# A change to a kernel

A Trainium2 kernel in Tile. Each change is traced through the code before it is run; then its result is given, and at the end why.

## The inputs

From the reference program:

~~~python
D_MODEL = 1024
BATCH = 1
SEQ = 256
DEPTH = 1
CTX_LEN = 256
GRID_W = 64
EXPAND = 2
D_INNER = EXPAND * D_MODEL
D_FOURIER = D_INNER // 4
FOURIER_GROUP = 64
N_FOURIER_GROUPS = D_FOURIER // FOURIER_GROUP
D_SSD = D_INNER - D_FOURIER
SSD_HEAD_DIM = 64
N_SSD_HEADS = D_SSD // SSD_HEAD_DIM
N_BC_GROUPS = 4
HEADS_PER_GROUP = N_SSD_HEADS // N_BC_GROUPS
D_STATE = 128
CONV_K = 3
CONV_CH = D_SSD + 2 * N_BC_GROUPS * D_STATE
CHUNK = 128
D_PROJ = 2 * D_FOURIER + D_SSD + CONV_CH + 2 * N_SSD_HEADS
PROJ_SPLITS = (D_FOURIER, 2 * D_FOURIER, 2 * D_FOURIER + D_SSD, 2 * D_FOURIER + D_SSD + CONV_CH)
EPS = 1e-6
DEPTH_2 = 2
ATTN_BLOCK = 128
ROPE_BASE = 10000.0
RMS_EPS = 1e-6
DIFF_HEADS = 4
DIFF_HEAD_DIM = 64
NA_HEADS = 8
NA_HEAD_DIM = 64
NA_WIN_ROWS_MAX = 8
NA_WIN_COLS = 16
MLA_HEADS = 8
MLA_Q_RANK = 256
MLA_KV_RANK = 128
MLA_NOPE_DIM = 64
MLA_ROPE_DIM = 32
MLA_V_DIM = 64
RET_HEADS = 4
RET_QK_DIM = 64
RET_V_DIM = 128
RET_CHUNK = 128
N_EXPERTS = 16
def setup_inputs(seed=0):
    out = dict(first_inputs(seed))
    for name, value in second_inputs(seed + 1).items():
        if name != "x":
            out[name + "_2"] = value
    return out
def setup_inputs(seed=0):
    import zlib
    import numpy as np
    out = dict(_drawn_inputs(seed))
    spreads = {}
    factors = {'ctx': 7.348,
     'c_ctx': 8.0,
     'norm_w': 2.762,
     'conv_b': 5.532,
     'd_skip': 4.593,
     'ssd_norm_w': 3.82,
     'b_fourier': 8.0,
     'ada_b_2': 3.713,
     'norm_mix_2': 8.0,
     'norm_ffn_2': 7.07,
     'final_norm_2': 2.709,
     'diff_lambda_2': 4.645,
     'diff_subln_2': 8.0,
     'na_rpb_2': 8.0,
     'mla_q_norm_2': 8.0,
     'mla_kv_norm_2': 8.0}
    for name, (base, spread) in spreads.items():
        noise = np.random.default_rng([zlib.crc32(name.encode()), seed]).standard_normal(out[name].shape)
        drawn = base * np.exp(spread * noise) if base else spread * noise
        out[name] = jnp.asarray(drawn.astype(out[name].dtype))
    for name, factor in factors.items():
        out[name] = (out[name] * factor).astype(out[name].dtype)
    return out
~~~

## The kernel

This version passes the check below. Parts that the changes do not touch are left out, as marked.

~~~python
import math
from contextlib import ExitStack
import numpy as np
import concourse.bass as bass
import concourse.tile as tile
from concourse import mybir
from concourse._compat import with_exitstack
import concourse._compat as _compat
def _quiet(msg, *args, **kwargs):
    pass
_compat.warn_once_per_call_stack = _quiet
_compat.log.warn_once_per_call_stack = _quiet
try:
    import concourse.bass as _b
    _b.log.warn_once_per_call_stack = _quiet
except Exception:
    pass
F32 = mybir.dt.float32
F32R = mybir.dt.float32r
AF = mybir.ActivationFunctionType
OP = mybir.AluOpType
AX = mybir.AxisListType
PSUM = bass.MemoryType.PSUM
EPS = 1e-6
NRING = 4
NHI = 4
def _constants():
# ... lines 28 to 32 left out
    iota1 = np.tile(np.arange(1, 33, dtype=f), (128, 1))
# ... lines 34 to 77 left out
    even = np.concatenate([np.tile(c64, (2, 1)), np.tile(s64, (2, 1)), perm, na.reshape(128, 128), flip], 1)
# ... lines 79 to 95 left out
def kernel_body(ctx, tc, A, out, dbg=None):
    nc = tc.nc
    dbg = dbg or {}
    V, S, G, PE = nc.vector, nc.scalar, nc.gpsimd, nc.tensor
    def enter(stack=None, **kw):
        return (stack or ctx).enter_context(tc.tile_pool(**kw))
# ... lines 102 to 106 left out
    PS = {"turn": 0, "stack": ExitStack()}
    def banks(**n):
        PS["stack"].close()
        PS["stack"] = ExitStack()
        PS["turn"] += 1
        PS["pool"] = enter(PS["stack"], name=f"ps{PS['turn']}", bufs=1, space=PSUM, reuse_waits="tile")
        PS["n"] = n
    def ps_(tag):
        return PS["pool"].tile([128, 512], F32, name="ps_" + tag, tag=tag, bufs=PS["n"][tag])
    def psa():
        return ps_("a")
    def psb():
        return ps_("b")
    banks(a=4, b=4)
    def mm(o, l, r, start=True, stop=True, **kw):
        PE.matmul(o, l, r, start=start, stop=stop, **kw)
    flip_eng = [0]
    def evac(o, i):
        flip_eng[0] ^= 1
        if flip_eng[0]:
            S.activation(o, i, AF.Copy)
        else:
            V.tensor_copy(o, i)
    def affine(o, i, scale, shift):
        flip_eng[0] ^= 1
        if flip_eng[0]:
            S.activation(o, i, AF.Identity, bias=shift, scale=scale)
        else:
            V.tensor_scalar(o, i, scale, shift, op0=OP.mult, op1=OP.add)
    def scaled(o, i, scale):
        flip_eng[0] ^= 1
        if flip_eng[0]:
            S.activation(o, i, AF.Copy, scale=scale)
        else:
            V.tensor_scalar(o, i, scale, None, op0=OP.mult)
    def dump(name, ap):
        if name in dbg:
            S.dma_start(dbg[name], ap)
    def bcast(ap, shape):
        return ap.to_broadcast(shape)
    def load_w(src, parts, k0=0, k=8):
        n = sum(m for _, m in parts)
        w = ring.tile([128, 2048], F32, name="w", tag="w")
        wv = w[:, :k * n].rearrange("p (k n) -> p k n", k=k)
        sv = src.rearrange("(k p) n -> p k n", p=128)[:, k0:k0 + k]
        o = 0
        for c0, m in parts:
            nc.sync.dma_start(wv[:, :, o:o + m], sv[:, :, c0:c0 + m])
            o += m
        return wv
    flip_lo = [0]
    hi_tags = ["wi", "wh"]
    def split(wv):
        k, n = wv.shape[1], wv.shape[2]
        hi_tags.append(hi_tags.pop(0))
        t = hring.tile([128, 2, 1024], F32R, name="wh", tag=hi_tags[0])
        hv, lo = (t[:, i, :k * n].rearrange("p (k n) -> p k n", k=k) for i in range(2))
        S.activation(hv, wv, AF.Copy)
        flip_lo[0] = (flip_lo[0] + 1) % 3
        (G if flip_lo[0] == 0 else V).tensor_tensor(lo, wv, hv, op=OP.subtract)
        return hv, lo
    def mm3(o, l, r, start, stop):
        mm(o, l[0], r[0], start, False)
        mm(o, l[0], r[1], False, False)
        mm(o, l[1], r[0], False, stop)
    ALL = slice(None)
    def cut(pair, *idx):
        return [t[idx] for t in pair]
    def products(wv, outs, first=True, last=True):
        k, n = wv.shape[1], wv.shape[2]
        kh = max(1, min(k, 1024 // n))
        for k0 in range(0, k, kh):
            k1 = min(k, k0 + kh)
            part = split(wv[:, k0:k1])
            for o, f in outs:
                for i in range(k0, k1):
                    l, r = f(i, cut(part, ALL, i - k0))
                    mm3(o, l, r, first and i == 0, last and i == k - 1)
            yield
    def now(gen):
        for _ in gen:
            pass
    def as_rows(yT, c0, n, k0=0):
        return lambda k, w: (cut(w, ALL, slice(c0, c0 + 128)), cut(yT, ALL, k0 + k, n if isinstance(n, slice) else slice(0, n)))
    def as_cols(yT, t, k0=0, c=ALL):
        return lambda k, w: (cut(yT, ALL, k0 + k, slice(128 * t, 128 * t + 128)), cut(w, ALL, c))
    kb = pers.tile([128, 672], F32, name="kb")
    ident = kb[:, 0:128]
    tri = kb[:, 128:640].rearrange("p (a b) -> p a b", a=4)
    iota1 = kb[:, 640:672]
    ones = pers.tile([128, 128], F32, name="ones")
    misc = pers.tile([128, 5], F32, name="misc")
    mhalf = misc[:, 0:1]
    def tr(o, i):
        n = i.shape[0]
        PE.transpose(o, i, ident[:n, :n])
    def tr_at(o, i):
        n = i.shape[0]
        mm(o, i, ident[:n, :n])
    VC = pers.tile([128, 96], F32, name="VC")
    BC = pers.tile([128, 120], F32, name="BC")
    SC = pers.tile([128, 8, 2, 32], F32, name="SC")
    x = pers.tile([128, 2, 1024], F32, name="x")
    M1 = pers.tile([128, 24, 2], F32, name="M1")
    M2 = [pers.tile([128, 48, 2], F32, name=f"M2_{l}") for l in range(2)]
    MS = pers.tile([128, 5, 8, 2], F32, name="MS")
    def tokens(ap):
        return ap.rearrange("o (t p) d -> p (o t) d", p=128)
    hts = ExitStack()
    htp = enter(hts, name="hTp", bufs=1, side="right", reuse_waits="tile")
    hT = [htp.tile([128, 8, 512], F32R, name=f"hT{i}") for i in range(2)]
    CV = htp.tile([128, 200], F32, name="CV")
    pro = ExitStack()
    pp = enter(pro, name="pro", bufs=1, reuse_waits="tile")
    cx = pp.tile([128, 2, 1024], F32, name="cx")
    v1 = pp.tile([128, 128], F32, name="v1")
    v2 = pp.tile([128, 2, 128], F32, name="v2")
    v4 = pp.tile([128, 128], F32, name="v4")
    v5 = pp.tile([24, 256], F32, name="v5")
    def rows_in(t, r0, ap, eng=G):
        n = ap.shape[0]
        eng.dma_start(t[r0:r0 + n, :], ap)
        return r0 + n
    def conditions(i, names, engs):
        v = pp.tile([16, 128], F32, name=f"v0{i}")
# ... lines 232 to 256 left out
    VCI = {"norm_w": 0}
# ... lines 258 to 290 left out
    def vcol(name, i):
        c = VCI[name] + i
        return VC[:, c:c + 1]
    early = {}
    def ada_early(l, s, slots):
        src = A["ada_w_2"][l].rearrange("(k p) n -> p k n", p=128)
        early[l, s] = []
        for b in range(2):
            pool, tag = slots[b]
            w = pool.tile([128, 2048], F32, name="wm", tag=tag).rearrange("p (k n) -> p k n", k=4)
            nc.sync.dma_start(w, src[:, 4 * b:4 * b + 4, 512 * s:512 * s + 512])
            early[l, s].append(w)
    def in_pairs(j, n=128):
        c = 256 * (j // 2) + j % 2
        return slice(c, c + 2 * n - 1, 2)
    def ada(src, s, pair, cols, bias, between=None, bank=None, ws=None):
# ... lines 307 to 317 left out
        r = rowp.tile([128, 512], F32, name="ra", tag="r")
# ... lines 319 to 324 left out
    def ada1(s, bank=None, between=None):
        ada(w_ada, s, 0, M1, BC[:, 0:24], between, bank)
    def ada2(l, s):
        ada(A["ada_w_2"][l], s, 1, M2[l], BC[:, 24 + 48 * l:72 + 48 * l], ws=early.pop((l, s), None))
    def scale_cols(i, sc, name, off, c=slice(0, 8)):
        n = c.stop - c.start
        o = VCI[name] + off + c.start
        V.scalar_tensor_tensor(MS[:, i, c], sc[:, c], 1.0, bcast(VC[:, o:o + n, None], [128, n, 2]),
                               op0=OP.add, op1=OP.mult)
    def diag(col, h):
        t = rowp.tile([128, 512], F32, name="dg", tag="r")
        G.tensor_tensor(t.rearrange("p (a b) -> p a b", a=4), bcast(ident[:, None, :], [128, 4, 128]),
                        bcast(col[:, 4 * h:4 * h + 4, None], [128, 4, 128]), op=OP.mult)
        return t
    def gate_bcast(o, col, h):
        p = psb()
        mm(p, ones, diag(col, h))
        evac(o, p)
    powed = [None]
    def rstd(ss, n, width, q=None):
        m = sm.tile([128, n], F32, name="ms")
        V.tensor_scalar(m, ss, 1.0 / width, EPS, op0=OP.mult, op1=OP.add)
        if q is None:
            q = sm.tile([128, n], F32, name="rs")
        powed[0] = G.tensor_tensor(q, m, bcast(mhalf, [128, n]), op=OP.pow).ins
        return q
    def normed(o, src, junk=None):
        ss = sm.tile([128, 2, 2], F32, name="ss4")
# ... lines 353 to 364 left out
    def mod_T(xn, dst, i, shift, st):
        for kk in range(4):
# ... lines 367 to 371 left out
            t = rowp.tile([128, 512], F32, name="r", tag="r").rearrange("p (j n) -> p j n", j=2)
# ... lines 373 to 384 left out
        V.tensor_scalar(m, z, 0.0, None, op0=OP.max)
        V.tensor_scalar(u, z, 0.0, None, op0=OP.min)
        V.tensor_tensor(u, u, m, op=OP.subtract)
        S.activation(e, u, AF.Exp)
        V.tensor_scalar(u, e, 1.0, None, op0=OP.add)
        S.activation(l, u, AF.Ln)
        V.tensor_scalar(d, u, -1.0, None, op0=OP.add)
        V.tensor_scalar(g, d, 0.0, None, op0=OP.is_equal)
        V.tensor_tensor(d, d, g, op=OP.add)
        V.reciprocal(d, d)
        V.tensor_tensor(l, l, d, op=OP.mult)
        V.tensor_tensor(l, l, g, op=OP.add)
        V.tensor_tensor(l, l, e, op=OP.mult)
        V.tensor_tensor(m, m, l, op=OP.add)
        return m
    xn = pp.tile([128, 2, 1024], F32, name="xn")
    cn = pp.tile([128, 2, 1024], F32, name="cn")
    hf = pp.tile([128, 8, 512], F32, name="hf")
# ... lines 403 to 407 left out
    after = powed[0]
# ... lines 409 to 414 left out
    def mod_half(i):
        scale_cols(0, M1[:, 8:16, :], "norm_w", 0, slice(4 * i, 4 * i + 4))
        for k in range(4 * i, 4 * i + 4):
            t = rowp.tile([128, 512], F32, name="r", tag="r")
            for st in range(2):
                c = slice(256 * st, 256 * st + 256)
                V.tensor_scalar(t[:, c], hf[:, k, c], MS[:, 0, k, st:st + 1], M1[:, k, st:st + 1], op0=OP.mult, op1=OP.add)
            S.activation(hT[0][:, k], t, AF.Copy)
            (G if k % 2 else V).tensor_tensor(hT[1][:, k], t, hT[0][:, k], op=OP.subtract)
    def chan2(parts, n):
        ps = [psa()[:, 0:n] for j in range(2)]
        return ps, products(load_w(w_in, parts),
                            [(ps[j], as_rows(hT, 128 * j, n)) for j in range(2)])
    mod_half(0)
    started = [chan2([(256 * j, 256)], 256) for j in range(1)]
    for ps, g_ in started:
# ... lines 431 to 447 left out
    hp = sp.tile([128, 2, 48], F32, name="hp")
    dsk = sp.tile([128, 24], F32, name="dsk")
    def bc_rows(src, n):
        return bass.AP(tensor=src.tensor, offset=src.offset, ap=[[0, 128], [1, n]])
# ... lines 452 to 454 left out
    trr = sp.tile([128, 2, 128], F32R, name="trr")
    V.tensor_copy(trr, tri[:, 2:4])
    ah = [sp.tile([128, 2, 48], F32R, name=f"ah{i}") for i in range(2)]
    dt = sp.tile([128, 4, 48], F32, name="dt")
    a = sp.tile([128, 4, 48], F32, name="a")
    ea = sp.tile([128, 6, 48], F32, name="ea")
    ws = sp.tile([128, 3, 48], F32, name="ws")
    def time_steps():
# ... lines 463 to 465 left out
        r = rowp.tile([128, 512], F32, name="r", tag="r")
# ... lines 467 to 470 left out
        w7 = fp_.tile([128, 7, 192], F32, name="w7", tag="uc")
# ... lines 472 to 479 left out
    def decay_sums():
        p = psb()
        def asum(c0, mat, tile_i, d, start=True, stop=True):
            mm(p[:, c0 + 24 * d:c0 + 24 * d + 24], mat, a[:, tile_i, 24 * d:24 * d + 24], start=start, stop=stop)
        for c in range(2):
# ... lines 485 to 489 left out
        asum(144, ones, 3, 0, start=False)
# ... lines 491 to 493 left out
        asum(192, ones, 2, 1, start=False)
# ... lines 495 to 500 left out
    def heads(t, g):
        return t.rearrange("p (d g r) -> p d g r", d=2, g=4)[:, :, g, :, None]
    def conv(ps, ch, dst=None):
        acc = wk.tile([128, 512], F32, name="acc", bufs=3)
        has_ctx = dst is None
        n = 512 if has_ctx else 256
        def tap(i, j):
            c = (3 * i + j) * 20 + ch
            return CV[:, c:c + 1]
# ... lines 510 to 531 left out
    def some_ada(n):
        for _ in range(min(n, len(todo))):
            f = todo.pop(0)
            f[0](*f[1:])
    def out_part(yT, k0, nk, first):
        for h in range(2):
            w = load_w(w_out, [(512 * h, 512)], k0=k0, k=nk)
            ps = [psa() for t in range(2)]
            yield from products(w, [(ps[t], as_cols(yT, t)) for t in range(2)])
            for t in range(2):
                d = acc_o[:, t, 512 * h:512 * h + 512]
                if first:
                    evac(d, ps[t])
                else:
                    V.tensor_tensor(d, d, ps[t], op=OP.add)
    fs = ExitStack()
    fp_ = enter(fs, name="b1f", bufs=1, reuse_waits="tile")
    wdt = fp_.tile([128, 8, 48], F32, name="wdt")
    S.dma_start(wdt, w_in.rearrange("(k p) n -> p k n", p=128)[:, :, 5120:5168])
    wdh = fp_.tile([128, 8, 48], F32R, name="wdh")
    S.activation(wdh, wdt, AF.Copy)
    wdl = fp_.tile([128, 8, 48], F32R, name="wdl")
    V.tensor_tensor(wdl, wdt, wdh, op=OP.subtract)
    def fourier():
        kd = fp_.tile([128, 1280], F32, name="kd")
# ... lines 557 to 559 left out
        uT = fp_.tile([128, 4, 256], F32, name="uT")
        zT = fp_.tile([128, 4, 256], F32, name="zT")
# ... lines 562 to 568 left out
        uc = fp_.tile([128, 2, 2, 512], F32, name="uc", tag="uc")
        mT = fp_.tile([128, 4, 256], F32, name="mT")
        xf = [fp_.tile([128, 4, 256], F32R, name=f"xf{i}") for i in range(2)]
# ... lines 572 to 604 left out
    def hd(ap):
        return ap.rearrange("p (r e) -> p r e", e=64)
    def hd2(ap):
        return ap.rearrange("p d (r e) -> p d r e", e=64)
    GA = {}
    def dense_group(g):
        gp = (wa, wb)[g % 2]
        xs = gp.tile([128, 4, 384], F32, name="xs")
        Bt = gp.tile([128, 4, 128], F32, name="Bt")
        bT = gp.tile([128, 256], F32, name="bT")
        cT = gp.tile([128, 256], F32, name="cT")
        zs = gp.tile([128, 2, 384], F32, name="zs")
# ... lines 617 to 631 left out
        ps = psa()[:, 0:256]
        yield from products(load_w(w_in, [(4608 + 128 * g, 128)]), [(ps, as_rows(hT, 0, 256))])
        conv(ps, 16 + g, cT)
        ps = [psa()[:, 0:384] for t in range(2)]
# ... lines 636 to 641 left out
    def decay_group(g):
        for c in range(2):
            parts = []
            for d in range(2):
                hi_tags.append(hi_tags.pop(0))
                t = hring.tile([128, 2, 1024], F32R, name="wh", tag=hi_tags[0])
# ... lines 648 to 664 left out
    def ssd_group(g):
        xs, Bt, bT, cT, zs = GA.pop(g)
        def weighted(src, w):
            t = wk.tile([128, 2, 384], F32, name="w3")
            G.tensor_tensor(hd2(t), src, bcast(w, [128, 2, 6, 64]), op=OP.mult)
            return t
        h0 = GA["wm"].tile([128, 2, 384], F32, name="h0")
        xw = [weighted(bcast(hd(xs[:, 2 + i])[:, None], [128, 2, 6, 64]), heads(ws[:, 1 + i], g)) for i in range(2)]
        cb = GA["wm"].tile([128, 2, 2, 128], F32, name="cb")
        ps = psb()
# ... lines 675 to 679 left out
        def mask(c):
            w = wk.tile([128, 2, 384], F32, name="w3").rearrange("p a (r l) -> p (a r) l", l=128)
            for r in range(6):
                h = 6 * g + r
                S.activation(w[:, r], cb[:, c, 0], AF.Copy, scale=dt[:, c, h:h + 1])
                V.scalar_tensor_tensor(w[:, r], cb[:, c, 1], dt[:, c, 24 + h:25 + h], w[:, r], op0=OP.mult, op1=OP.add)
            V.tensor_tensor(GA["mt"][:, c], GA["mt"][:, c], w, op=OP.mult)
# ... lines 687 to 694 left out
        hs = GA["wm"].tile([128, 2, 384], F32, name="hs")
# ... lines 696 to 703 left out
        gy = GA["wm"].tile([128, 2, 384], F32, name="gy")
        ss = sm.tile([128, 2], F32, name="ssg")
        for c in range(2):
# ... lines 707 to 709 left out
            y = GA["wm"].tile([128, 2, 384], F32, name="y")
# ... lines 711 to 729 left out
        xg = [GA["wm"].tile([128, 3, 256], F32R, name=f"xg{i}") for i in range(2)]
# ... lines 731 to 739 left out
    def out_group(g):
        yield from out_part(GA.pop(g), 4 + 3 * g, 3, False)
    held = [0]
    def weave(main, other=(), rate=1.0, n_ada=0.0):
# ... lines 744 to 756 left out
    def chain(*gens):
        for g_ in gens:
            yield from g_
    def open_wm():
        fs.close()
        GA["wm"] = enter(b1, name="b1m", bufs=1, reuse_waits="tile")
        GA["mt"] = GA["wm"].tile([128, 2, 6, 128], F32, name="mt")
        yield
# ... lines 765 to 769 left out
    c_n = tcp.tile([128, 2, 1024], F32, name="c_n")
    def ctx_norm():
        nc.sync.dma_start(c_n, tokens(A["ctx_2"]))
        yield
        normed(c_n, c_n, psb)
        yield
    for g in range(3):
        prev = [out_group(g - 1)] if g else []
        more = [ctx_norm()] if g == 1 else []
# ... lines 779 to 791 left out
    def pair8(pool, tag):
        return [pool.tile([128, 8, 256], F32R, name=f"{tag}{i}", tag=f"{tag}{i}") for i in range(2)]
    def even_dense(st, eT, KV, Q, rope=None):
        def chan(i, dst, scale, rot):
            for j2 in range(2):
                ps = [psa()[:, 0:256] for j in range(2)]
                yield from products(load_w(e_in, [(512 * i + 256 * j2, 256)]),
                                    [(ps[j], as_rows(eT, 128 * j, 256)) for j in range(2)])
                for j in range(2):
# ... lines 801 to 805 left out
                    if rot:
# ... lines 807 to 809 left out
                        t = rowp.tile([128, 512], F32, name="tmp", tag="r")
# ... lines 811 to 813 left out
        def tok(i, dst):
            for j in range(2):
                ps = [psa()[:, 0:256] for t in range(2)]
                yield from products(load_w(e_in, [(512 * i + 256 * j, 256)]),
                                    [(ps[t], as_cols(eT, t)) for t in range(2)])
                for t in range(2):
                    evac(dst[:, 512 * t + 256 * j:512 * t + 256 * j + 256], ps[t])
# ... lines 821 to 831 left out
    Qc = e1.tile([128, 8, 256], F32, name="Q", tag="q1")
    KVc = e2.tile([128, 4, 1024], F32, name="KV", tag="kv1")
# ... lines 834 to 838 left out
    xr = bo.tile([128, 2, 1024], F32, name="xr")
    S.dma_start(xr, tokens(A["x"]))
    fnw = bo.tile([128, 1024], F32, name="fnw")
    S.dma_start(fnw, bc_rows(A["final_norm_w"], 1024))
    ss = sm.tile([128, 2], F32, name="ss")
    for h in range(2):
        g1t = bo.tile([128, 512], F32, name="g1t", bufs=2)
# ... lines 846 to 856 left out
    def out_proj(pool, yT, src, col, dst, gts=None):
        for h in range(2 if gts is not None else 0):
            gate_bcast(gts[:, h], col, h)
        for h in range(2):
            if gts is None:
                gt = pool.tile([128, 512], F32, name="gt")
                gate_bcast(gt, col, h)
            else:
                gt = gts[:, h]
            ps = [psa() for t in range(2)]
            for b in range(2):
                w = load_w(src, [(512 * h, 512)], k0=4 * b, k=4)
                yield from products(w, [(ps[t], as_cols(yT, t, 4 * b)) for t in range(2)], b == 0, b == 1)
            for t in range(2):
                d = dst[:, t, 512 * h:512 * h + 512]
                tmp = rowp.tile([128, 512], F32, name="tmp", tag="r")
                V.tensor_tensor(tmp, ps[t], gt, op=OP.mult)
                V.tensor_tensor(d, d, tmp, op=OP.add)
    def softmax_p(wp, ps, n, scale, name, npr=3):
        mx = sm.tile([128, 1], F32, name="mx", bufs=6)
        V.reduce_max(mx, ps[:, :n], axis=AX.X)
        nb = sm.tile([128, 1], F32, name="nb", bufs=6)
        V.tensor_scalar(nb, mx, -scale, None, op0=OP.mult)
        pr = wp.tile([128, 512], F32, name=name, tag="pr", bufs=npr)
        su = sm.tile([128, 1], F32, name="su", bufs=6)
        S.activation(pr[:, :n], ps[:, :n], AF.Exp, bias=nb, scale=scale, accum_out=su)
        return pr, su
    def transposed(wp, pr, nk):
        pt = psb()
        for i in range(nk):
            tr(pt[:, 128 * i:128 * i + 128], pr[:, 128 * i:128 * i + 128])
        o = wp.tile([128, 4, 128], F32, name="prT", bufs=2)
        evac(o[:, :nk], pt[:, :128 * nk].rearrange("p (a b) -> p a b", b=128))
        return o
    def to_T(src, dst, cols=None):
        for kk in range(4):
# ... lines 893 to 897 left out
            hi, lo = (d[:, 2 * kk:2 * kk + 2].rearrange("p a b -> p (a b)") for d in dst)
            c = None if cols is None else cols(2 * kk)
            if c is None:
                S.activation(hi, p, AF.Copy)
                V.tensor_tensor(lo, p, hi, op=OP.subtract)
# ... lines 903 to 905 left out
    RWC = tri[:, 0].rearrange("p (k n) -> p k n", k=8)
    AFF = [BC[:, 32 * s:32 * s + 32].rearrange("p (t e) -> p t e", t=2) for s in range(2)]
    RW = [tri[:, 2].rearrange("p (k n) -> p k n", k=8), RWC]
    def router_rows(l):
        nc.sync.dma_start(RW[l].rearrange("p (m i) n -> p m (i n)", i=2), A["moe_router_2"][l].rearrange("(m p i) n -> p m (i n)", p=128, i=2))
    router_rows(0)
    RWS = {}
    POS = [tri[:, 1, 32 * s:32 * s + 32].rearrange("p (t e) -> p t e", t=2) for s in range(2)]
    RSH = [tri[:, 1, 64 + 16 * s:80 + 16 * s] for s in range(2)]
    def router(l, s):
        t = rowp.tile([128, 512], F32, name="rs_", tag="r")
        G.tensor_tensor(t[:, 0:128].rearrange("p (k n) -> p k n", k=8), RW[l],
                        bcast(M2[l][:, 24:32, s, None], [128, 8, 16]), op=OP.mult)
        V.reduce_sum(t[:, 128:144], t[:, 0:128].rearrange("p (k n) -> p n k", k=8), axis=AX.X)
        p = psb()
        mm(p[:, 0:16], ones, t[:, 128:144])
        V.tensor_copy(RSH[s], p[:, 0:16])
        RWS[s] = RWC if s else RW[l]
        G.tensor_tensor(RWS[s], RW[l], bcast(MS[:, 2 + 2 * l, :, s, None], [128, 8, 16]), op=OP.mult)
    TB = {}
    QS = [misc[:, 1 + 2 * s:3 + 2 * s] for s in range(2)]
    def route(l, s, src, at="a", tag="b", jt="b"):
        TB[s] = tag
        aff, pos = AFF[s], POS[s]
        ss = sm.tile([128, 2, 2], F32, name="ss4")
        lt = ps_(at)
        for kk in range(4):
            xT = rowp.tile([128, 512], F32, name="xT", tag="r")
            p = ps_(TB[s])
            for j in range(2):
                for t in range(2):
# ... lines 937 to 941 left out
            if kk % 2 == 1:
                h = kk // 2
                junk = ps_(jt)
                for t in range(2):
                    S.activation(junk, src[:, t, 512 * h:512 * h + 512], AF.Square, accum_out=ss[:, t, h:h + 1])
# ... lines 947 to 957 left out
        st_ = sm.tile([128, 4], F32, name="st_")
# ... lines 959 to 965 left out
        aT = rowp.tile([128, 512], F32, name="aT", tag="r")[0:16].rearrange("p (a b) -> p a b", a=2)
        p = ps_(TB[s])
        for t in range(2):
            tr(p[:16, 128 * t:128 * t + 128], aff[:, t])
        m8 = sm.tile([16, 8], F32, name="m8")
# ... lines 971 to 975 left out
        sel = sm.tile([128, 2, 16], F32, name="sel", bufs=2)
        p = ps_(TB[s])
        for t in range(2):
            tr(p[:, 16 * t:16 * t + 16], aT[:, 0, 128 * t:128 * t + 128])
        V.tensor_scalar(sel, p[:, 0:32].rearrange("p (t e) -> p t e", t=2), 0.0, None, op0=OP.is_lt)
        p = ps_(TB[s])
        mm(p[:, 0:32], tri[:, 3], sel.rearrange("p t e -> p (t e)"), stop=False)
        mm(p[:, 16:32], ones, sel[:, 0], start=False)
        V.scalar_tensor_tensor(pos, p[:, 0:32].rearrange("p (t e) -> p t e", t=2), 1.0, sel, op0=OP.add, op1=OP.mult)
        yield
    def moe(l, streams, stk):
        ns = len(streams)
        nj = 4 // ns
        W = 32 * ns
        N = 1024 // nj
        mp = enter(stk, name=f"moe{l}", bufs=1, reuse_waits="tile")
        xe = {}
        def inputs(part):
            if ns == 2:
                v = mp.tile([128, 2048], F32, name="xe", tag=("xe0", "xf0", "xe0", "xf1")[part])
            elif part == 0:
                v = mp.tile([128, 1024], F32, name="xe", tag="xe0")
            elif part == 1:
                v = xe["y"][:, 1024:2048]
            else:
                if part == 2:
                    xe["f"] = mp.tile([128, 2048], F32, name="xf", tag="xf0")
                v = xe["f"][:, 1024 * (part - 2):1024 * (part - 1)]
            xe[part] = v.rearrange("p (k e w) -> p k e w", k=8, e=4)
        Ps = {}
        gts = mp.tile([128, 2, 512], F32, name="gts", tag="xe0")
        G2 = SC.rearrange("p a b c -> p (a b c)")[:, 0:N]
        shift = M2[l][:, 24:32, :]
        i_sc = 2 + 2 * l
        def chosen(part, of=tuple(reversed(range(ns)))):
            if part not in xe:
                inputs(part)
                P = mp.tile([128, ns, 2, 4, 32], F32, name="P", tag="P")
                for s in range(ns):
                    Ps[s, part] = P[:, s]
            for s in of:
                P = Ps[s, part]
                for t in range(2):
                    V.tensor_tensor(P[:, t], bcast(iota1[:, None, :], [128, 4, 32]),
                                    bcast(POS[s][:, t, 4 * part:4 * part + 4, None], [128, 4, 32]), op=OP.is_equal)
                    V.tensor_scalar(P[:, t], P[:, t], QS[s][:, t:t + 1], None, op0=OP.mult)
        def gather(s, part, k, ps=None):
            ps = (ps_("g" if ns == 2 else "a")[:, 0:128] if ps is None else ps).rearrange("p (e w) -> p e w", w=32)
            for t in range(2):
                mm(ps, streams[s][:, t, in_pairs(k)], Ps[s, part][:, t], start=t == 0, stop=t == 1)
            affine(xe[part][:, k, :, 32 * s:32 * s + 32], ps, MS[:, i_sc, k, s:s + 1], shift[:, k, s:s + 1])
        def gates(qt):
            p = psa() if ns == 1 else psb()
            for s in range(ns):
                Pg = rowp.tile([128, 512], F32, name="Pg", tag="r")
                for t in range(2):
                    g_ = Pg[:, 128 * t:128 * t + 128].rearrange("p (e w) -> p e w", w=32)
                    e4 = slice(4 * qt, 4 * qt + 4)
                    V.tensor_tensor(g_, bcast(iota1[:, None, :], [128, 4, 32]),
                                    bcast(POS[s][:, t, e4, None], [128, 4, 32]), op=OP.is_equal)
                    G.tensor_tensor(g_, g_, bcast(AFF[s][:, t, e4, None], [128, 4, 32]), op=OP.mult)
                    tr(p[:, 256 * s + 128 * t:256 * s + 128 * t + 128], Pg[:, 128 * t:128 * t + 128])
            PgT = rowp.tile([128, 512], F32, name="PgT", tag="r")
            evac(PgT[:, 0:256 * ns], p[:, 0:256 * ns])
            return PgT
        def gate2():
            p = psb()
            for s in range(ns):
                for h in range(2):
                    dg = diag(M2[l][:, 40:48, s], h)
                    for j in range(nj * h // 2, nj * (h + 1) // 2):
                        o = 32 * (ns * j + s)
                        mm(p[o:o + 32, :N], ones[:, 0:32], dg[:, N * j - 512 * h:N * j - 512 * h + N])
            evac(G2, p[:, :N])
        apart_ = [(mp, "ye")] + [(mp, f"xf{i}") for i in range(2 * ns - 1)]
        slots = {"first": [], "all": []}
        def load_m(src, k0, apart=False):
            if not slots["first"]:
                slots["first"] += slots["all"]
            pool, tag = slots["first"].pop(0)
            w = pool.tile([128, 2048], F32, name="wm", tag=tag).rearrange("p (k n) -> p k n", k=2)
            sv = src.rearrange("(m p i) n -> p m i n", p=128, i=2)[:, k0 // 2]
            if apart:
                for k in range(2):
                    nc.sync.dma_start(w[:, k], sv[:, k])
            else:
                nc.sync.dma_start(w, sv)
            return w
        def ffn(lhs, src, before=None, last=False):
            ps = psa()
            for kk in range(4):
                w = load_m(src, 2 * kk, last and kk == 3)
                for k in range(2):
                    if before and 2 * kk + k + 1 < 8:
                        before(2 * kk + k + 1)
                    for j in range(nj):
                        mm(ps[W * j:W * j + W, :N], lhs(2 * kk + k), w[:, k, N * j:N * j + N],
                           start=kk == 0 and k == 0, stop=kk == 3 and k == 1)
            return ps
        def ahead(tag):
            chosen(0, (1,))
            for k in range(8):
                if k % 4 == 0:
                    p = ps_(tag)
                gather(1, 0, k, p[:, 128 * (k % 4):128 * (k % 4) + 128])
                if k % 2:
                    yield
        def run():
            yes = {}
            if ns == 1:
                acc = [psb() for j in range(4)]
            def work(name, n):
                return rowp.tile([128, 512], F32, name=name, tag="r")[:, :n]
            chosen(0, (0,))
            late = [(s, part, k) for part in ((1, 3, 2) if ns == 2 else (1, 2, 3)) for k in range(8) for s in range(ns)]
            turn = [0.0]
            def first(k):
                if k < 7:
                    gather(0, 0, k + 1)
            def more(_):
                if late and e >= ((0, 1, 4, 3) if ns == 2 else (0, 1, 1, 1))[late[0][1]]:
                    turn[0] += 0.8
                    if turn[0] >= 1.0:
                        turn[0] -= 1.0
                        s, part, k = late.pop(0)
                        if part not in xe:
                            chosen(part)
                        gather(s, part, k)
            gather(0, 0, 0)
            first(0)
            for e in range(16):
                def xk(k):
                    return xe[e // 4][:, k, e % 4]
                hook = more if e else first
                p1 = ffn(xk, A["moe_w1_2"][l, e], hook)
                hid = work("hid", N)
                S.activation(hid, p1[:, :N], AF.Silu)
                p3 = ffn(xk, A["moe_w3_2"][l, e])
                V.tensor_tensor(hid, hid, p3[:, :N], op=OP.mult)
                nblk = N // 128
                pt = psa() if ns == 1 else ps_("t")
                for c in range(nblk):
                    tr(pt[:, 128 * c:128 * c + 128], hid[:, in_pairs(c)])
                hidT = work("hidT", N).rearrange("p (c w) -> p c w", c=nblk)
                evac(hidT, pt[:, :N].rearrange("p (c w) -> p c w", c=nblk))
                py = ffn(lambda K: hidT[:, K % nblk, W * (K // nblk):W * (K // nblk) + W], A["moe_w2_2"][l, e],
                         more, last=e == 15)
                if e == 0:
                    gate2()
                if e == 0 or ns == 2 and e % 4 == 0:
                    xe["y"] = mp.tile([128, 2048], F32, name="ye", tag=("ye", "xf2")[e // 4 % 2])
                    ye = yes[e // 4] = xe["y"].rearrange("p (s n) -> p s n", s=2)
                o = 32 * (e % 4)
                for j in range(nj):
                    for s in range(ns):
                        i = 32 * (ns * j + s)
                        V.tensor_tensor(ye[o:o + 32, s, N * j:N * j + N], py[i:i + 32, :N], G2[i:i + 32, :], op=OP.mult)
                qt = (e + 1) // 4 - 1 if ns == 1 or e > 5 else 0
                if e % 4 < 3 and (ns == 1 or e != 5) or ns == 2 and e == 3:
                    continue
                assert ns == 1 or not late
                PgT = gates(qt)
                for s in reversed(range(ns)):
                    for t in range(2):
                        for h in range(2):
                            ps = acc[2 * t + h] if ns == 1 else psb()
                            mm(ps, PgT[:, 256 * s + 128 * t:256 * s + 128 * t + 128],
                               yes[qt if ns == 2 else 0][:, s, 512 * h:512 * h + 512],
                               start=ns > 1 or e == 3, stop=ns > 1 or e == 15, skip_group_check=ns == 1)
                            if ns > 1 or e == 15:
                                d = streams[s][:, t, 512 * h:512 * h + 512]
                                V.tensor_tensor(d, d, ps, op=OP.add)
            stk.close()
# ... lines 1149 to 1153 left out
    ke = l2.tile([128, 896], F32, name="ke")
# ... lines 1155 to 1158 left out
    lp = rowp.tile([128, 512], F32, name="lp", tag="r")[:, 0:256].rearrange("p (a b) -> p a b", a=4)
# ... lines 1160 to 1162 left out
    lam = l2.tile([128, 4], F32, name="lam")
# ... lines 1164 to 1168 left out
    subl = l1.tile([128, 1], F32, name="subl")
    V.tensor_scalar(subl, vcol("diff_subln_2", 0), 1.0 - lam_init, None, op0=OP.mult)
    xn = l2.tile([128, 2, 1024], F32, name="xn", tag="q0")
# ... lines 1172 to 1174 left out
    KVx = l2.tile([128, 4, 1024], F32, name="KV", tag="kv0")
    Qx = l2.tile([128, 8, 256], F32, name="Q", tag="q0")
    def even_attend(st, Q, Y, nb_t=None):
# ... lines 1178 to 1180 left out
        def scores(kind, ch, qs, bias=None):
            pss = [psa(), psa()]
            hs_ = [slice(64 * c, 64 * c + 64) for c in range(2)]
            for c in range(2 if bias is not None else 0):
                mm(pss[c][:, 0:256], flipm, bias[c], stop=False)
            for i, kv in enumerate(KVs):
                for c in range(2):
                    mm(pss[c][:, 256 * i:256 * i + 256], Q[hs_[c], 4 * kind + ch, qs],
                       kv[hs_[c], kind, 256 * ch:256 * ch + 256], start=i > 0 or bias is None)
            return pss
        def values(o, aT, kind, c):
            for i in range(nk):
                mm(o, aT[:, i], KVs[i // 2][:, 2 + kind, 512 * (i % 2) + c:512 * (i % 2) + c + o.shape[1]],
                   start=i == 0, stop=i == nk - 1)
        for t in range(2):
            qs = slice(128 * t, 128 * t + 128)
            po = psb()
            r0 = sm.tile([128, 4], F32, name="r0")
            for h in range(4):
                pr = [softmax_p(l2, ps, n, 1.0, "pr") for ps in scores(0, h, qs)]
                rc = sm.tile([128, 1], F32, name="rc", bufs=6)
# ... lines 1202 to 1210 left out
            ss = sm.tile([128, 4], F32, name="ss4")
            for h in range(4):
                tmp = rowp.tile([128, 512], F32, name="tmp", tag="r")
# ... lines 1214 to 1217 left out
            su8 = sm.tile([128, 8], F32, name="su8")
            for hh in range(4):
                prs = [softmax_p(l2, ps, n, 1.0, "pr")
                       for ps in scores(1, hh, qs, None if nb_t is None else [nb_t[:, t, 2 * hh + c] for c in range(2)])]
                for c, (pr, su) in enumerate(prs):
                    h = 2 * hh + c
# ... lines 1224 to 1231 left out
    Yc = l1.tile([128, 2, 1024], F32, name="Y")
# ... lines 1233 to 1237 left out
    nb_t = l3.tile([128, 2, 8, 256], F32, name="nb_t")
# ... lines 1239 to 1248 left out
    xc = xcp.tile([128, 2, 1024], F32, name="xc")
    S.dma_start(xc, tokens(A["ctx_2"]))
    Yx = l1.tile([128, 2, 1024], F32, name="Y")
# ... lines 1252 to 1267 left out
    mx = enter(ms, name="mx0", bufs=4, reuse_waits="tile")
    early_slots = [(e1, "E0"), (e1, "E1"), (e1, "q1")] or [(mx, "wx")] * 4
    for i, (_, l_, s_) in enumerate(todo[-held[0]:][:1]):
        ada_early(l_, s_, early_slots[2 * i:2 * i + 2])
    def out_and_route(out, rt, other, rate):
        a_ = 0.0
        for n, _ in enumerate(out):
            a_ += rate
            while a_ >= 1.0:
                next(other, None)
                a_ -= 1.0
            if n in (4, 5):
                next(rt)
        for _ in other:
            pass
# ... lines 1283 to 1309 left out
    on = enter(ons, name="on", bufs=1, reuse_waits="tile")
    xn1 = on.tile([128, 2, 1024], F32, name="xn1", tag="N")
# ... lines 1312 to 1314 left out
    oT = [ohp.tile([128, 8, 512], F32R, name=f"oT{i}") for i in range(2)]
    op_, or_, ol = [enter(ods, name="od" + n, bufs=1, reuse_waits="tile") for n in "arl"]
    o_in = A["odd_w_in_2"].rearrange("o d n -> (o d) n")
    for st, src in ((1, xn1), (0, None)):
        if src is None:
            src = op_.tile([128, 2, 1024], F32, name="xn0", tag="kT")
            normed(src, x)
        mod_T(src, lambda k: cut(oT, ALL, k, slice(256 * st, 256 * st + 256)), 3, M2[1][:, 0:8, :], st)
    ko = ol.tile([128, 552], F32, name="ko")
    S.dma_start(ko, A["k_odd"][:, 0:552])
    cos3, sin3, perm3 = ko[64:96, 0:256], ko[64:96, 256:512], ko[64:96, 512:544]
    exq = ko[:, 544:552].rearrange("p (a t d) -> p a t d", a=2, t=2)
    wu = or_.tile([128, 2560], F32, name="wu", tag="W")
# ... lines 1328 to 1333 left out
    lg = or_.tile([128, 2, 4], F32, name="lg")
    dec = or_.tile([128, 2, 2, 2, 4], F32, name="dec")
    cqT = ol.tile([128, 2, 256], F32, name="cqT")
    ckT = ol.tile([128, 512], F32, name="ckT")
    krT = ol.tile([128, 512], F32, name="krT")
    kr = krT[64:96, :]
    rqT = or_.tile([128, 2, 256], F32, name="rqT")
    rkT = or_.tile([128, 2, 256], F32, name="rkT")
    kw = or_.tile([128, 2, 2, 256], F32, name="kw")
    rv = or_.tile([128, 4, 512], F32, name="rv")
    Y = on.tile([128, 2, 1024], F32, name="Yo", tag="N")
    rg = Y[:, :, 512:1024]
    def decays():
        lt = rowp.tile([128, 512], F32, name="sp8", tag="r")
        lgt = lt[:, 64:72]
        S.dma_start(lgt, bc_rows(A["ret_decay_logit_2"], 8))
        V.tensor_scalar(lgt, lgt, -1.0, None, op0=OP.mult)
        sp8 = softplus(lt[:, 0:48].rearrange("p (a b) -> p a b", a=6), lgt)
        V.tensor_scalar(lg.rearrange("p a b -> p (a b)"), sp8, -1.0, None, op0=OP.mult)
        for h in range(4):
            V.tensor_tensor(dec[:, :, :, :, h].rearrange("p a t d -> p (a t) d"), exq.rearrange("p a t d -> p (a t) d"),
                            bcast(lg[:, None, :, h], [128, 4, 2]), op=OP.mult)
        S.activation(dec, dec, AF.Exp)
        V.tensor_scalar(dec[:, 1], dec[:, 1], 0.125, None, op0=OP.mult)
    decays()
    pl = [psa() for i in range(4)]
    for b in range(2):
        w = load_w(o_in, [(0, 416)], k0=4 * b, k=4)
        now(products(w, [(pl[i][:, (0 if i < 2 else 256):416],
                          as_cols(oT, i, 4 * b, slice(0 if i < 2 else 256, 416))) for i in (2, 3, 0, 1)], b == 0, b == 1))
    def latents():
        pk, pc, pq = psb(), psb(), psb()
        for i in range(4):
            ps = pl[i]
            t = rowp.tile([128, 512], F32, name="lat", tag="r")
            ss = sm.tile([128, 2], F32, name="ss")
# ... lines 1370 to 1393 left out
        tmp = rowp.tile([128, 512], F32, name="tmp", tag="r")
# ... lines 1395 to 1398 left out
    U = {}
    def ups():
        U["kT"] = kT = op_.tile([96, 8, 512], F32, name="kT", tag="kT")
        U["qT"] = qT = op_.tile([96, 8, 256], F32, name="qT")
        U["vm"] = vm = op_.tile([128, 4, 512], F32, name="vm")
        G.tensor_copy(kT[64:96, :, :], bcast(kr[:, None, :], [32, 8, 512]))
        for hh in range(4):
            ps = psa()
            for i in range(2):
                h = 2 * hh + i
# ... lines 1409 to 1415 left out
            tmp = rowp.tile([128, 512], F32, name="tmp", tag="r")
# ... lines 1417 to 1420 left out
        for hh in range(4):
            ps = psa()
            mm(ps, wkv[:, 128 * hh:128 * hh + 128], ckT)
            for i in range(2):
                evac(kT[0:64, 2 * hh + i], ps[64 * i:64 * i + 64])
            yield
        for i in range(4):
            ps = psa()
            mm(ps, ckT[:, 128 * i:128 * i + 128], wkv[:, 512:1024])
            evac(vm[:, i], ps)
            yield
    def ret_dense():
        pq = [psa()[:, 0:256] for j in range(2)]
        yield from products(load_w(o_in, [(416, 256)]), [(pq[j], as_rows(oT, 128 * j, 256)) for j in range(2)])
        for j in range(2):
            evac(rqT[:, j], pq[j])
        w = load_w(o_in, [(672, 256)])
        pq = [psa()[:, 0:256] for j in range(4)]
        yield from products(w, [(pq[j], as_rows(oT, 128 * j, 256)) for j in range(2)]
                            + [(pq[j], as_cols(oT, j)) for j in range(2, 4)])
# ... lines 1441 to 1446 left out
        for c0, dst, n in ((928, rv, 4), (1184, rv, 4), (1440, rg, 2), (1696, rg, 2)):
            h = slice(256, 512) if c0 in (1184, 1696) else slice(0, 256)
            w = load_w(o_in, [(c0, 256)])
            pq = [psa()[:, 0:256] for i in range(n)]
# ... lines 1451 to 1461 left out
    def retention():
        rel = rowp.tile([128, 512], F32, name="rel", tag="r")
        nc.sync.dma_start(rel, A["k_odd"][:, 552:1064])
        D = or_.tile([128, 4, 512], F32, name="D", tag="W")
        for h in range(4):
            tmp = rowp.tile([128, 512], F32, name="tmp", tag="r")
# ... lines 1468 to 1471 left out
        sst = rs_.tile([128, 2, 2, 128], F32, name="sst")
        ps = psa()
# ... lines 1474 to 1494 left out
        for t in range(2):
            qs = slice(128 * t, 128 * t + 128)
            cr = rs_.tile([128, 2, 2, 2, 128], F32, name="cr")
# ... lines 1498 to 1517 left out
            ss = sm.tile([128, 2, 2], F32, name="ss4")
# ... lines 1519 to 1526 left out
    def mla():
        kT, qT, vm = U["kT"], U["qT"], U["vm"]
        scale = 96.0 ** -0.5
        for t in range(2):
            qs = slice(128 * t, 128 * t + 128)
            po = psb()
            su8 = sm.tile([128, 8], F32, name="su8")
# ... lines 1534 to 1572 left out
    fw = fn.tile([128, 1024], F32, name="fw")
    G.dma_start(fw, bc_rows(A["final_norm_2"], 1024))
    o = fn.tile([128, 2, 1024], F32, name="o")
    for t in range(2):
        ss = sm.tile([128, 2], F32, name="ss")
# ... lines 1578 to 1587 left out
_INS = ["x", "c", "ctx", "c_ctx", "norm_w", "w_ada", "b_ada", "w_in", "conv_w", "conv_b", "dt_bias", "a_log",
# ... lines 1589 to 1592 left out
def kernel(**inputs):
# ... lines 1594 to 1599 left out
    for name, arr in feeds.items():
        arrays[f"in_{name}_dram"] = arr
        aps[name] = nc.dram_tensor(f"in_{name}_dram", arr.shape, mybir.dt.from_np(arr.dtype), kind="ExternalInput").ap()
    out = nc.dram_tensor("out_0_dram", (1, 256, 1024), F32, kind="ExternalOutput").ap()
# ... lines 1604 to 1608 left out
~~~

## The check

Each version is built for the chip and then run in the instruction-level simulator with its race detector on. The run must end, and the outputs must be finite and agree with the reference within bounds. A version can fail by a data race, a semaphore race, a deadlock, NaN or inf, wrong values, a read of memory that it has not written, or a refusal by the build. The simulator fills memory that was never written with NaN and refuses most reads of bytes that still belong to an earlier tile. Tile gives a tile its slot at its first write; tiles of one tag take their slots in the order in which the code first writes them, while other ready work may be reordered; a deadlock over slots is found when the kernel is built. The race detector takes semaphore waits and drains, with what follows from them, as order. Queue order serves between TensorE's matmuls and transposes, except in the row-tile case below; on another engine it does not order a compute instruction's write after an earlier compute instruction's read, whatever the distance. It also counts as data races, when nothing orders them, two engines on one PSUM bank and 32-partition quadrant, reads included; two matmuls from different row tiles of one tiling mode into one bank and quadrant; and two Pool instructions in which different Q7 cores both read or both write the same 16 partitions, the cores being counted from each operand's start partition. A wait on an engine's compute instruction covers its earlier compute instructions. Most reads of SBUF or PSUM bytes last written under another tensor's name are refused, padding included.

## Change 1, to the kernel above

~~~diff
--- before.py
+++ after.py
@@ -1024,13 +1024,13 @@
             for t in range(2):
                 mm(ps, streams[s][:, t, in_pairs(k)], Ps[s, part][:, t], start=t == 0, stop=t == 1)
             affine(xe[part][:, k, :, 32 * s:32 * s + 32], ps, MS[:, i_sc, k, s:s + 1], shift[:, k, s:s + 1])
-        def gates(qt):
+        def gates(qt, e=None):
             p = psa() if ns == 1 else psb()
             for s in range(ns):
                 Pg = rowp.tile([128, 512], F32, name="Pg", tag="r")
                 for t in range(2):
                     g_ = Pg[:, 128 * t:128 * t + 128].rearrange("p (e w) -> p e w", w=32)
-                    e4 = slice(4 * qt, 4 * qt + 4)
+                    e4 = slice(4 * qt, 4 * qt + 4) if e is None else slice(e, e + 1)
                     V.tensor_tensor(g_, bcast(iota1[:, None, :], [128, 4, 32]),
                                     bcast(POS[s][:, t, e4, None], [128, 4, 32]), op=OP.is_equal)
                     G.tensor_tensor(g_, g_, bcast(AFF[s][:, t, e4, None], [128, 4, 32]), op=OP.mult)
@@ -1125,26 +1125,46 @@
                 if e == 0 or ns == 2 and e % 4 == 0:
                     xe["y"] = mp.tile([128, 2048], F32, name="ye", tag=("ye", "xf2")[e // 4 % 2])
                     ye = yes[e // 4] = xe["y"].rearrange("p (s n) -> p s n", s=2)
+                if e == 15:
+                    break
                 o = 32 * (e % 4)
                 for j in range(nj):
                     for s in range(ns):
                         i = 32 * (ns * j + s)
                         V.tensor_tensor(ye[o:o + 32, s, N * j:N * j + N], py[i:i + 32, :N], G2[i:i + 32, :], op=OP.mult)
-                qt = (e + 1) // 4 - 1 if ns == 1 or e > 5 else 0
-                if e % 4 < 3 and (ns == 1 or e != 5) or ns == 2 and e == 3:
+                qt = {3: 0, 7: 1, 11: 2, 14: 3}.get(e) if ns == 1 else {5: 0, 7: 1, 11: 2, 14: 3}.get(e)
+                if qt is None:
                     continue
                 assert ns == 1 or not late
+                K = 96 if qt == 3 else 128
                 PgT = gates(qt)
+                if e == 14:
+                    PgE = gates(None, 15)
                 for s in reversed(range(ns)):
                     for t in range(2):
                         for h in range(2):
                             ps = acc[2 * t + h] if ns == 1 else psb()
-                            mm(ps, PgT[:, 256 * s + 128 * t:256 * s + 128 * t + 128],
-                               yes[qt if ns == 2 else 0][:, s, 512 * h:512 * h + 512],
-                               start=ns > 1 or e == 3, stop=ns > 1 or e == 15, skip_group_check=ns == 1)
-                            if ns > 1 or e == 15:
+                            mm(ps, PgT[0:K, 256 * s + 128 * t:256 * s + 128 * t + 128],
+                               yes[qt if ns == 2 else 0][0:K, s, 512 * h:512 * h + 512],
+                               start=ns > 1 or e == 3, stop=ns > 1 or e == 14, skip_group_check=ns == 1)
+                            if ns > 1 or e == 14:
                                 d = streams[s][:, t, 512 * h:512 * h + 512]
                                 V.tensor_tensor(d, d, ps, op=OP.add)
+            y15 = work("y15", N)
+            V.tensor_tensor(y15, py[:, :N], G2, op=OP.mult)
+            for t in range(2):
+                if ns == 1:
+                    pss = [psa() for j in range(4)] if t else acc
+                else:
+                    pss = [ps_("bbgg"[i]) for i in range(4)]
+                parts = [(s, j) for s in reversed(range(ns)) for j in range(nj)]
+                for s, j in parts:
+                    i = 32 * (ns * j + s)
+                    mm(pss[nj * s + j][:, :N], PgE[i:i + 32, 256 * s + 128 * t:256 * s + 128 * t + 128], y15[i:i + 32],
+                       tile_position=(i, 0))
+                for s, j in parts:
+                    d = streams[s][:, t, N * j:N * j + N]
+                    V.tensor_tensor(d, d, pss[nj * s + j][:, :N], op=OP.add)
             stk.close()
         return run, gts, apart_, slots, ahead
     el1, el2, el3 = ExitStack(), ExitStack(), ExitStack()
~~~

### Trace

1. The diff, hunk by hunk.
   - `gates(qt, e=None)`: `e4` becomes `slice(e, e + 1)` when `e` is given. It touches `Pg`, `PgT` (rowp tag "r") and one bank of tag "a" (ns=1) or "b" (ns=2).
   - `if e == 15: break` sits before the multiply into `ye`.
   - `qt` comes from dictionaries, and `K` is 96 for `qt == 3`.
   - `PgE = gates(None, 15)` is made at e=14.
   - The combine matmuls use rows `0:K`; the last group stops at e=14.
   - After the loop: `y15` (tag "r"), then four K=32 matmuls per t with `tile_position=(i, 0)`. Their banks are `acc` and psa (ns=1) or "bbgg" (ns=2). Adds into `streams` follow.

2. Control flow. For ns=2 the old code let through e=5 (qt 0), 7 (1), 11 (2) and 15 (3), and skipped 3. The new dictionary gives 5:0, 7:1, 11:2, 14:3. For ns=1 the old trips were 3, 7, 11, 15; the new are 3, 7, 11, 14. `assert ns == 1 or not late` is still first met at e=5 with the same `late`. For ns=1 the accumulation group stays whole: start at e=3, stop at e=14.

3. Does `gates(None, 15)` evaluate `4 * qt` with None? The conditional expression takes the `slice(e, e + 1)` arm only, so it does not. `POS[s][:, t, 15:16, None]` is [128,1,1], broadcast to [128,4,32]. A sliced size-1 dim is already broadcast in `bcast(mhalf, [128, n])`, where `mhalf = misc[:, 0:1]`. All four 32-column blocks of `Pg` hold expert 15's gates, so after the transpose rows 32b+w of `PgE` hold slot w for every b.

4. Do rows 96:128 of `yes` leak in at e=14? For ns=2, `yes[3]` is a new tile at e=12, written at rows 0:32, 32:64, 64:96 for e=12, 13, 14. Rows 96:128 are never written. The matmul reads `[0:K]` with K=96 on both operands. For ns=1 the single tile's rows 96:128 hold expert 11, equally outside 0:96. Experts 12 to 14 are combined here and 15 later, each once.

5. Layout of `y15`. In `ffn`, `mm(ps[W * j:W * j + W, :N], ...)` with W=32·ns places stream s, block j on partitions 32(ns·j+s). For ns=2: j=0 gives 0 and 32, j=1 gives 64 and 96. `y15 = py[:, :N] * G2` covers [128, N] with N=512, or 256 for ns=1. `G2` is written on all 128 partitions by `evac(G2, p[:, :N])` at e=0. The multiply has one PSUM and one SBUF input, both from partition 0, so it is legal on VectorE. The old multiply used the same rows i on both inputs.

6. The tail matmuls. For ns=2, t=0, `parts` is (1,0),(1,1),(0,0),(0,1): i = 32, 96, 0, 64, banks index 2, 3, 0, 1. Output [128, 512] is exactly one bank. lhsT `PgE[i:i+32, 256s+128t:+128]` and rhs `y15[i:i+32]` both start at partition i, and the output starts at 0, so `(i, 0)` agrees with the Trainium skill's rule that row comes from the operands' start and column from the output's. For ns=1, i=32j with N=256; columns 128t..128t+128 lie within the 256 that gates evacuates. The target `streams[s][:, t, N*j:N*j+N]` matches the old `ye[..., N * j:N * j + N]` column order.

7. Could two row tiles meet in one bank and quadrant? Each of the four matmuls has its own `ps_` tile, one bank each, and `start`/`stop` default to True. For ns=1, t=0 reuses `acc`, last written by the K=96 matmuls. Between them stands `V.tensor_tensor(d, d, ps, op=OP.add)` at e=14, which reads that bank: the add waits for the matmul, and the new write must wait for the add. A chain through VectorE orders the pair. The psa tiles at t=1 take banks of `p1`, `p3`, `pt`, `py`, each read by ScalarE or VectorE before release. For ns=2, t=1 takes b and g slots after the adds that read their earlier tiles, and g's earlier gathers were read by `affine`.

8. Could the bank slots deadlock? The counts passed to `banks` for the MoE are left out. Suppose b or g had one slot only: the second g tile waits for the add of (1,0), which depends on that one matmul alone. It then proceeds, since no matmul needs two tiles at once. In ns=1, `acc` holds the b tiles and t=1 asks for a tiles, which free the same way; `py` in a is freed by the `y15` multiply, which precedes every tail matmul. The tag "g" exists for ns=2, as `gather` already uses it. This closes without knowing the counts.

9. Could the rowp tag "r" deadlock? `PgE` is first written at e=14 and read until the last t. After it come `hid`, `hidT`, `y15`, and nothing else from "r" until the run ends. rowp's `bufs` is in left-out lines. Slots come from those free: `hid` frees after its transposes, `hidT` after `w2`'s matmuls, and `y15` needs only `py`. So two slots suffice with `PgE` holding one. Were slots strictly cyclic, four would be needed, since `y15` is the third tile after `PgE`. In the passing kernel, `rel` is taken before four `tmp` tiles in `retention`, but its later reads are left out. This point stays partly open. At e=14 itself, `PgT` and the second `gates` call's `Pg` are freed by reads that do not depend on `PgE`.

10. First writes. `PgE[:, 0:256·ns]` is written whole by `evac`; `p` is filled by transposes of fully written `Pg` halves. `y15[:, :N]` is written whole. No unwritten byte is read. In `gates` the Pool multiply is in place over the same 128 partitions as before, and VectorE's `is_equal` feeds it as before.

11. Numeric order. The two adds into the same `streams` slice, at e=14 and in the tail, are both VectorE instructions on one tile and are ordered by its dependencies. Splitting expert 15 from the sum changes only fp32 rounding.

12. Weighing. Layout, gates and row exclusion are consistent. The riskiest new access is the four row-tiled matmuls into reused banks; it closes by one `ps_` tile per row tile and the VectorE add between uses. What remains is the unseen slot count of tag "r", and acceptance of the explicit 32-row `tile_position`. The forecast is a pass.

Verdict before the run: it passes the check (chance of passing: 82 in 100).

### Result

The version passed the check. It also gave the right result on a Trainium2 chip.

## Why change 1 passed

A near version failed with a data race:

~~~text
PsumBankConflict: PSUM bank conflict (core 0): PE WRITE(ps_b_11356) and the earlier PE WRITE(ps_b_11356) both use PSUM bank 1, partitions 0-31, and nothing orders them: the earlier instruction is PE instruction #7960 and engine PE is only synchronized with PE instructions through #7957. PSUM collision: two Tensor Engine matmuls from different row tiles (stationary operands at SBUF partitions 32 and 0, tiling mode 32x128) write the same PSUM bank quadrant (partitions 0-127 and 0-127) without ordering. The PE array runs different row tiles of one tiling mode concurrently; on trn2 this is NRT error 1004 (PSUM_COLLISION) at 4 or more fp32 columns per matmul and silently wrong sums at 1-2 columns [cut]
~~~

From that version to this one:

~~~diff
--- before.py
+++ after.py
@@ -1147,30 +1147,23 @@
                             mm(ps, PgT[0:K, 256 * s + 128 * t:256 * s + 128 * t + 128],
                                yes[qt if ns == 2 else 0][0:K, s, 512 * h:512 * h + 512],
-                               start=ns > 1 or e == 3, stop=ns > 1, skip_group_check=ns == 1)
-                            if ns > 1:
+                               start=ns > 1 or e == 3, stop=ns > 1 or e == 14, skip_group_check=ns == 1)
+                            if ns > 1 or e == 14:
                                 d = streams[s][:, t, 512 * h:512 * h + 512]
                                 V.tensor_tensor(d, d, ps, op=OP.add)
             y15 = work("y15", N)
             V.tensor_tensor(y15, py[:, :N], G2, op=OP.mult)
-            if ns == 1:
-                for n in range(2):
-                    for i in range(4):
-                        j, t = ((0, 0), (2, 0), (1, 1), (3, 1))[i]
-                        t = (t + n) % 2
-                        mm(acc[2 * t + j // 2][:, N * (j % 2):N * (j % 2) + N], PgE[32 * j:32 * j + 32, 128 * t:128 * t + 128],
-                           y15[32 * j:32 * j + 32], start=False, stop=True, skip_group_check=True, tile_position=(32 * j, 0))
-                    if n == 0:
-                        mm(psa()[:, 0:8], ones, iota1[:, 0:8])
             for t in range(2):
-                pss = acc[2 * t:2 * t + 2] if ns == 1 else [ps_("bbgg"[i]) for i in range(4)]
-                for s in reversed(range(ns)):
-                    for j in range(nj if ns > 1 else 0):
-                        i = 32 * (ns * j + s)
-                        mm(pss[2 * s + j], PgE[i:i + 32, 256 * s + 128 * t:256 * s + 128 * t + 128], y15[i:i + 32],
-                           tile_position=(i, 0))
-                for s in reversed(range(ns)):
-                    for h in range(2):
-                        d = streams[s][:, t, 512 * h:512 * h + 512]
-                        V.tensor_tensor(d, d, pss[h if ns == 1 else 2 * s + h], op=OP.add)
+                if ns == 1:
+                    pss = [psa() for j in range(4)] if t else acc
+                else:
+                    pss = [ps_("bbgg"[i]) for i in range(4)]
+                parts = [(s, j) for s in reversed(range(ns)) for j in range(nj)]
+                for s, j in parts:
+                    i = 32 * (ns * j + s)
+                    mm(pss[nj * s + j][:, :N], PgE[i:i + 32, 256 * s + 128 * t:256 * s + 128 * t + 128], y15[i:i + 32],
+                       tile_position=(i, 0))
+                for s, j in parts:
+                    d = streams[s][:, t, N * j:N * j + N]
+                    V.tensor_tensor(d, d, pss[nj * s + j][:, :N], op=OP.add)
             stk.close()
         return run, gts, apart_, slots, ahead
~~~

The easiest place to break was the tail, where four K=32 matmuls at `tile_position=(i, 0)` run on different row tiles, which the PE array may execute concurrently. `mm(pss[nj * s + j][:, :N], ...)` gives each (s, j) its own `ps_` tile, hence its own bank. For ns=1, t=0 the four go to `acc[0]` to `acc[3]`; t=1 takes four `psa()` tiles. The K=96 matmuls that wrote `acc` at e=14 are separated from the tail by `V.tensor_tensor(d, d, ps, op=OP.add)`, which reads each bank first.

The near version wrote `acc[2 * t + j // 2]` at columns `N * (j % 2)`. So j=0 and j=1 shared `acc[0]` for t=0 and `acc[2]` for t=1, and j=2 and j=3 shared `acc[1]` and `acc[3]`. Its only separator was `mm(psa()[:, 0:8], ones, iota1[:, 0:8])`, on the same queue. The message names row tiles 32 and 0, a `ps_b` tile and PE synchronized only through #7957; for ns=2 each `ps_b` tile takes a single tail matmul, so the pair is j=0 and j=1 of the ns=1 branch, in `acc[0]` or `acc[2]`.

The rule comes from the message and the Trainium skill's PSUM page: different row tiles of one tiling mode may not write one bank and quadrant unordered, and queue order does not order them. Disjoint columns do not help.

The trace in hindsight. Step 7 decided it: one bank per row tile, with a VectorE add between two uses of a bank. Recounted for ns=2, i = 32, 96, 0, 64 go to entries 2, 3, 0, 1 of `pss`, and `K` = 96 keeps out rows 96:128, which for ns=1 still hold expert 11. Step 8 closed without the left-out counts passed to `banks`; step 9 stayed partly open, because rowp's `bufs` is left out. The build settles that doubt, since no slot deadlock appeared, and shows that the builder accepts the 32-row `tile_position`. The chip run gave the right result as well.

To carry over. When a change splits a matmul into row tiles of one tiling mode with `tile_position`, check that each row tile writes its own PSUM bank or its own quadrant of the bank, or that a TensorE wait or drain (here the wait for another engine's read of the bank) stands before the next row tile writes the same bank and quadrant. Other columns of the bank, or a matmul in between, do not order them.
